# A change to a kernel

A Trainium2 kernel in raw Bass for eight cores. Each change is traced through the code before it is run; then its result is given, and at the end why.

## The reference

~~~python
import math
import jax, jax.numpy as jnp
from jax import lax
import numpy as np
D_MODEL = 1024
BATCH = 8
SEQ = 2048
DEPTH = 4
DEC_BATCH = 128
DEC_SEQ = 8
PAST_LEN = 16384
PAGE_SIZE = 128
N_MIXERS = 2
POOL_WINDOWS = (2, 4, 8, 16)
POOL_GROUPS = len(POOL_WINDOWS)
POOL_GW = D_MODEL // POOL_GROUPS
POOL_MAXW = max(POOL_WINDOWS)
POOL_BUF = POOL_MAXW - 1
GLA_HEADS = 4
GLA_DK = D_MODEL // 2
GLA_DV = D_MODEL
GLA_DKH = GLA_DK // GLA_HEADS
GLA_DVH = GLA_DV // GLA_HEADS
GLA_GATE_RANK = 16
GLA_GATE_TEMP = 16.0
GLA_CHUNK = 32
GLA_IN = 2 * GLA_DK + 2 * GLA_DV + GLA_GATE_RANK
D_FF = ((8 * D_MODEL + 3 * 256 - 1) // (3 * 256)) * 256
N_POOL_LAYERS = (DEPTH + 1) // 2
N_GLA_LAYERS = DEPTH // 2
EPS = 1e-6
kernel_name = "pool_gla_hybrid_decoder_step"
def rmsnorm(x, g):
    xf = x.astype(jnp.float32)
    y = xf * lax.rsqrt(jnp.mean(xf * xf, axis=-1, keepdims=True) + EPS)
    return y.astype(x.dtype) * g
def swiglu(h, w1, w3, w2):
    return (jax.nn.silu(h @ w1) * (h @ w3)) @ w2
def pool_mixer(u, ctx, pos, w_pool, scale):
    B, T, D = u.shape
    ext = jnp.concatenate([jnp.zeros((B, 1, D), u.dtype), ctx.astype(u.dtype), u], axis=1)
    cs = jnp.cumsum(ext.astype(jnp.float32), axis=1)
    lag = jnp.concatenate(
        [cs[:, POOL_MAXW - w:POOL_MAXW - w + T, g * POOL_GW:(g + 1) * POOL_GW]
         for g, w in enumerate(POOL_WINDOWS)], axis=-1)
    sums = (cs[:, POOL_MAXW:] - lag).reshape(B, T, POOL_GROUPS, POOL_GW)
    wins = jnp.array(POOL_WINDOWS, dtype=jnp.int32)
    counts = jnp.minimum(pos[:, None] + 1, wins[None, :]).astype(jnp.float32)
    pooled = sums / counts[None, :, :, None]
    diff = (pooled - u.astype(jnp.float32).reshape(B, T, POOL_GROUPS, POOL_GW)).astype(u.dtype)
    y = jnp.einsum('btgc,gcd->btgd', diff, w_pool).reshape(B, T, D) * scale
    new_ctx = ext[:, -POOL_BUF:]
    return y, new_ctx
def gla_recurrence(q, k, v, log_a, S0):
    B, T, H, _ = q.shape
    C = min(GLA_CHUNK, T)
    n = -(-T // C)
    pad = n * C - T
    def prep(t):
        t = jnp.pad(t.astype(jnp.float32), ((0, 0), (0, pad), (0, 0), (0, 0)))
        return t.reshape(B, n, C, H, t.shape[-1]).transpose(1, 0, 3, 2, 4)
    qs, ks, vs, gs = prep(q), prep(k), prep(v), prep(log_a)
    mask = jnp.tril(jnp.ones((C, C), dtype=bool))[:, :, None]
    def step(S, inp):
        qc, kc, vc, gc = inp
        b = jnp.cumsum(gc, axis=2)
        diff = b[:, :, :, None, :] - b[:, :, None, :, :]
        decay = jnp.exp(jnp.where(mask, diff, -jnp.inf))
        A = jnp.einsum('bhid,bhjd,bhijd->bhij', qc, kc, decay)
        o = jnp.einsum('bhij,bhjv->bhiv', A, vc) + jnp.einsum('bhid,bhdv->bhiv', qc * jnp.exp(b), S)
        b_last = b[:, :, -1:, :]
        S_new = jnp.exp(b_last[:, :, 0, :, None]) * S + jnp.einsum('bhjd,bhjv->bhdv', kc * jnp.exp(b_last - b), vc)
        return S_new, o
    S_fin, os_ = lax.scan(step, S0.astype(jnp.float32), (qs, ks, vs, gs))
    o = os_.transpose(1, 0, 3, 2, 4).reshape(B, n * C, H, -1)[:, :T]
    return o, S_fin
def gla_mixer(u, S0, w_in, w_a2, b_a, norm_w, w_o):
    B, T, _ = u.shape
    proj = u @ w_in
    q = proj[..., :GLA_DK].reshape(B, T, GLA_HEADS, GLA_DKH) * (GLA_DKH ** -0.5)
    k = proj[..., GLA_DK:2 * GLA_DK].reshape(B, T, GLA_HEADS, GLA_DKH)
    v = proj[..., 2 * GLA_DK:2 * GLA_DK + GLA_DV].reshape(B, T, GLA_HEADS, GLA_DVH)
    r = proj[..., 2 * GLA_DK + GLA_DV:2 * GLA_DK + 2 * GLA_DV]
    a_low = proj[..., 2 * GLA_DK + 2 * GLA_DV:]
    log_a = (jax.nn.log_sigmoid((a_low @ w_a2 + b_a).astype(jnp.float32)) / GLA_GATE_TEMP)
    log_a = log_a.reshape(B, T, GLA_HEADS, GLA_DKH)
    o, S = gla_recurrence(q, k, v, log_a, S0)
    o = o * lax.rsqrt(jnp.mean(o * o, axis=-1, keepdims=True) + EPS)
    o = o.astype(u.dtype) * norm_w.reshape(GLA_HEADS, GLA_DVH)
    o = o.reshape(B, T, GLA_DV) * jax.nn.silu(r)
    return o @ w_o, S.astype(S0.dtype)
def trunk(x, pool_ctx, gla_S, pos, norm_mix, norm_ffn, norm_final, pool_w, pool_scale,
          gla_w_in, gla_w_a2, gla_b_a, gla_norm, gla_w_o, ffn_w1, ffn_w3, ffn_w2):
    new_pool, new_gla = [], []
    for i in range(DEPTH):
        h = rmsnorm(x, norm_mix[i])
        j = i // N_MIXERS
        if i % N_MIXERS == 0:
            y, c = pool_mixer(h, pool_ctx[j], pos, pool_w[j], pool_scale[j])
            new_pool.append(c)
        else:
            y, S = gla_mixer(h, gla_S[j], gla_w_in[j], gla_w_a2[j], gla_b_a[j], gla_norm[j], gla_w_o[j])
            new_gla.append(S)
        x = x + y
        x = x + swiglu(rmsnorm(x, norm_ffn[i]), ffn_w1[i], ffn_w3[i], ffn_w2[i])
    return rmsnorm(x, norm_final), jnp.stack(new_pool), jnp.stack(new_gla)
def setup_inputs(seed: int = 0) -> dict:
    key = jax.random.key(seed)
    ks = jax.random.split(key, 20)
    f32 = jnp.float32
    nrm = lambda k, shape, s: jax.random.normal(k, shape, f32) * s
    return {
        "x_prompt": nrm(ks[0], (BATCH, SEQ, D_MODEL), 1.0),
        "x_sample": nrm(ks[1], (DEC_BATCH, DEC_SEQ, D_MODEL), 1.0),
        "state_pool": nrm(ks[2], (N_POOL_LAYERS, DEC_BATCH, POOL_BUF, D_MODEL), 1.0),
        "state_gla": nrm(ks[3], (N_GLA_LAYERS, DEC_BATCH, GLA_HEADS, GLA_DKH, GLA_DVH), 0.3),
        "norm_mix": 1.0 + nrm(ks[4], (DEPTH, D_MODEL), 0.02),
        "norm_ffn": 1.0 + nrm(ks[5], (DEPTH, D_MODEL), 0.02),
        "norm_final": 1.0 + nrm(ks[6], (D_MODEL,), 0.02),
        "pool_w": nrm(ks[7], (N_POOL_LAYERS, POOL_GROUPS, POOL_GW, POOL_GW), POOL_GW ** -0.5),
        "pool_scale": 1.0 + nrm(ks[8], (N_POOL_LAYERS, D_MODEL), 0.1),
        "gla_w_in": nrm(ks[9], (N_GLA_LAYERS, D_MODEL, GLA_IN), D_MODEL ** -0.5),
        "gla_w_a2": nrm(ks[10], (N_GLA_LAYERS, GLA_GATE_RANK, GLA_DK), GLA_GATE_RANK ** -0.5),
        "gla_b_a": nrm(ks[11], (N_GLA_LAYERS, GLA_DK), 0.1),
        "gla_norm": 1.0 + nrm(ks[12], (N_GLA_LAYERS, GLA_DV), 0.02),
        "gla_w_o": nrm(ks[13], (N_GLA_LAYERS, GLA_DV, D_MODEL), GLA_DV ** -0.5),
        "ffn_w1": nrm(ks[14], (DEPTH, D_MODEL, D_FF), D_MODEL ** -0.5),
        "ffn_w3": nrm(ks[15], (DEPTH, D_MODEL, D_FF), D_MODEL ** -0.5),
        "ffn_w2": nrm(ks[16], (DEPTH, D_FF, D_MODEL), D_FF ** -0.5),
    }
def reference(x_prompt, x_sample, state_pool, state_gla, norm_mix, norm_ffn, norm_final, pool_w, pool_scale,
              gla_w_in, gla_w_a2, gla_b_a, gla_norm, gla_w_o, ffn_w1, ffn_w3, ffn_w2):
    B, T = x_prompt.shape[0], x_prompt.shape[1]
    Bs, Ts = x_sample.shape[0], x_sample.shape[1]
    pos_prompt = jnp.arange(T, dtype=jnp.int32)
    pos_sample = PAST_LEN + jnp.arange(Ts, dtype=jnp.int32)
    pool0 = jnp.zeros((N_POOL_LAYERS, B, POOL_BUF, D_MODEL), x_prompt.dtype)
    gla0 = jnp.zeros((N_GLA_LAYERS, B, GLA_HEADS, GLA_DKH, GLA_DVH), jnp.float32)
    y_prompt, new_pool_prompt, new_gla_prompt = trunk(
        x_prompt, pool0, gla0, pos_prompt, norm_mix, norm_ffn, norm_final, pool_w, pool_scale,
        gla_w_in, gla_w_a2, gla_b_a, gla_norm, gla_w_o, ffn_w1, ffn_w3, ffn_w2)
    y_sample, new_pool_sample, new_gla_sample = trunk(
        x_sample, state_pool, state_gla, pos_sample, norm_mix, norm_ffn, norm_final, pool_w, pool_scale,
        gla_w_in, gla_w_a2, gla_b_a, gla_norm, gla_w_o, ffn_w1, ffn_w3, ffn_w2)
    return (y_prompt, y_sample, new_pool_prompt, new_gla_prompt, new_pool_sample, new_gla_sample)
~~~

## The kernel

This version passes the check below. Parts that the changes do not touch are left out, as marked.

~~~python
import contextlib
import collections
import numpy as np
import concourse.bass as bass
import concourse.mybir as mybir
from concourse.bass_utils import run_bass_kernel_spmd
F32 = mybir.dt.float32
BF16 = mybir.dt.bfloat16
AF = mybir.ActivationFunctionType
ALU = mybir.AluOpType
D = 1024
NC8 = 8
NCH = 8
# ... lines 14 to 16 left out
NT = SEQ + NSS * TS
# ... lines 18 to 21 left out
STS = [(0, 512), (512, 512), (1024, 512), (1536, 512), (2048, 128)]
SAMPLE = 4
# ... lines 24 to 27 left out
V_MIX = 0
# ... lines 29 to 33 left out
C_ID = 0
# ... lines 35 to 37 left out
C_IC = 400
NCONST = 460
# ... lines 40 to 42 left out
class Prog:
# ... lines 44 to 51 left out
        self.at = {e: 0.0 for e in self.ENGS}
# ... lines 53 to 57 left out
    def regions(ap):
# ... lines 59 to 77 left out
        if inner_s != 1 or nouter > 64:
            hi = f0 + sum((c - 1) * abs(s) for s, c in free) + 1
# ... lines 80 to 86 left out
        return ap.tensor.name.startswith("ps")
# ... lines 88 to 95 left out
        for lo, hi in ranges:
# ... lines 97 to 113 left out
    def add(self, eng, fn, reads=(), writes=(), is_dma=False, extra=(), took=0.3):
# ... lines 115 to 203 left out
    def finalize(self, nc, stack):
# ... lines 205 to 242 left out
        for ins in allins:
# ... lines 244 to 259 left out
            for k, (sem, val, d) in need_d.items():
# ... lines 261 to 263 left out
                ins.waits.append((sem, val))
# ... lines 265 to 268 left out
            for d in sorted(need_e.values(), key=lambda x: -x.uid):
                if known[d.eng] >= d.semval:
                    continue
                ins.waits.append((self.esem[d.eng], d.semval))
# ... lines 273 to 301 left out
class Step:
    __slots__ = ("fn", "need", "give", "urgent", "lane", "seq", "cells")
    def __init__(self, fn, need=(), give=(), urgent=False, lane=0):
        self.fn = fn
        self.urgent = urgent
        self.need = tuple(need)
        self.give = tuple(give)
        self.lane = lane
        self.seq = None
        self.cells = None
# ... lines 312 to 322 left out
class Ring:
# ... lines 324 to 334 left out
    def pump(self, most=None):
# ... lines 336 to 338 left out
        while most != 0 and self.free and self.todo:
            s = self.free.popleft()
            key, load = self.todo.popleft()
            self.held[key] = (s, load(s))
            most = most - 1 if most is not None else None
    def view(self, key):
        if self.still and key not in self.held:
            load = [f for k, f in self.todo if k == key][0]
# ... lines 347 to 351 left out
    def done(self, key):
        if self.still:
            return
        s, _ = self.held.pop(key)
# ... lines 356 to 360 left out
        for _ in range(k):
# ... lines 362 to 371 left out
def merge(P, banks, rings, counts, main, groups, slack, behind):
# ... lines 373 to 408 left out
    while True:
# ... lines 410 to 423 left out
        if heads:
# ... lines 425 to 429 left out
            if pick is None:
# ... lines 431 to 435 left out
                if cand:
                    t, _, s = min(cand)
# ... lines 438 to 446 left out
def build_program():
# ... lines 448 to 474 left out
    with stack:
        def sb(name, shape, dt):
            return stack.enter_context(nc.sbuf_tensor(name, list(shape), dt))
        xT = sb("xT", [128, NCH, NT], F32)
        hT = sb("hT", [128, NCH, NT], BF16)
# ... lines 480 to 485 left out
        cst = sb("cst", [128, NCONST], F32)
        smk = sb("smk", [128, NSCAN], BF16)
        idb = sb("idb", [128, 128], BF16)
# ... lines 489 to 498 left out
        class Area:
            def __init__(self, at):
                self.at = at
            def take(self, nbytes):
                r = self.at
                self.at += (nbytes + 127) // 128 * 128
                assert self.at <= ARENA_BYTES, self.at
                return r
            def f(self, n):
                o = self.take(4 * n)
                return arena[:, o // 4: o // 4 + n]
            def b(self, n):
                o = self.take(2 * n)
                return arena_b[:, o // 2: o // 2 + n]
# ... lines 513 to 519 left out
        def mm(out, lhsT, rhs, start=True, stop=True):
            k = many(rhs) * (4 if rhs.dtype == F32 else 1)
            return P.add("pe", lambda e: e.matmul(out, lhsT, rhs, start=start, stop=stop),
                         reads=[lhsT, rhs], writes=[out], took=max(k, 128) / 2400.0 + 0.003)
# ... lines 524 to 539 left out
        def tt(eng, out, in0, in1, op):
            return P.add(eng, lambda e: e.tensor_tensor(out, in0, in1, op), reads=[in0, in1], writes=[out],
                         took=dve_us(many(out)))
# ... lines 543 to 546 left out
        def stt(out, in0, scalar, in1, op0, op1):
            reads = [in0, in1] + ([] if isinstance(scalar, (int, float)) else [scalar])
            return P.add("dve", lambda e: e.scalar_tensor_tensor(out, in0, scalar, in1, op0, op1),
                         reads=reads, writes=[out], took=dve_us(many(out)) + 0.03)
        def scan(out, data0, data1, initial, op0, op1):
            reads = [data0, data1] + ([] if isinstance(initial, (int, float)) else [initial])
            return P.add("dve", lambda e: e.tensor_tensor_scan(out, data0, data1, initial, op0, op1),
                         reads=reads, writes=[out], took=dve_us(2 * many(out)))
        def cp(eng, out, in_):
            if eng == "act":
                return act(out, in_, AF.Copy)
            return P.add(eng, lambda e: e.tensor_copy(out, in_), reads=[in_], writes=[out], took=dve_us(many(out)))
        def memset(eng, out, val):
            return P.add(eng, lambda e: e.memset(out, val), writes=[out], took=dve_us(many(out)))
        def dma(q, out, in_):
            k = 1
            for _, c in list(out.ap):
                k *= c
            return P.add(q, lambda e: e.dma_start(out=out, in_=in_), reads=[in_], writes=[out], is_dma=True,
                         took=k * 4 / 220e3)
        def vcol(base, idx):
            return vecs[:, base + idx: base + idx + 1]
        dma("act", cst[:, 0:128], consts_d[:, 0:128])
        dma("act", vecs[:, :], vecs_d)
        dma("act", cst[:, 128:NCONST], consts_d[:, 128:NCONST])
        dma("pool", smk[:, :], scanm_d)
        ident = cst[:, C_ID:C_ID + 128]
        cp("dve", idb[:, :], ident)
# ... lines 575 to 577 left out
        ts1("dve", gnh, gnh, 0.5, ALU.mult)
        for j in range(2):
            ps2 = vecs[:, V_PSC + j * 8:V_PSC + j * 8 + 2]
            ts1("dve", ps2, ps2, 0.5, ALU.mult)
        fring = Ring(P, [s[:, :] for s in fslots])
        gring = Ring(P, [s[:, :] for s in gslots])
        def blocks_of(p):
            sizes = (6, 6, 6, 4) if p == 8 else (6, 8, 8)
            return [(sum(sizes[:i]), g) for i, g in enumerate(sizes)]
        def plan_ffn(p, l):
# ... lines 588 to 591 left out
            def rows(c0, g, m):
                def load(s):
                    v = s[:, 0:g * 256].rearrange("p (k n) -> p k n", k=g)
                    dma("pool", v, w2[l][c0 * 128:(c0 + g) * 128, m * 128:(m + 2) * 128]
                        .rearrange("(k p) n -> p k n", p=128))
                    return v
                return load
            def wide(c0, i):
                def load(s):
                    v = s.rearrange("p (k n) -> p k n", k=2)
                    dma("pool", v, w2[l][(c0 + 2 * i) * 128:(c0 + 2 * i + 2) * 128, :]
                        .rearrange("(k p) n -> p k n", p=128))
                    return v
                return load
            for bi, (c0, g) in enumerate(blocks_of(p)):
                for pr in range(g // 2):
                    fring.plan((p, bi, "w1", pr), cols(w1, c0 + 2 * pr))
                    fring.plan((p, bi, "w3", pr), cols(w3, c0 + 2 * pr))
                if p == 8 and bi == 3:
                    for i in range(g // 2):
                        fring.plan((p, bi, "w2", i), wide(c0, i))
                    continue
                for mp in range(4):
                    fring.plan((p, bi, "w2", mp), rows(c0, g, 2 * mp))
        def plan_gla(p, j):
            wi = w_in[j].rearrange("(k p) n -> p k n", p=128)
            def qk(h):
                def load(s):
                    v = s.rearrange("p (a k n) -> p a k n", a=2, k=8)
                    for a in range(2):
                        dma("pool", v[:, a], wi[:, :, a * 512 + h * 128:a * 512 + (h + 1) * 128])
                    return v
                return load
            def vr(h, base):
                def load(s):
                    v = s.rearrange("p (k n) -> p k n", k=8)
                    dma("pool", v, wi[:, :, base + h * 256:base + (h + 1) * 256])
                    return v
                return load
            def wo(h):
                def load(s):
                    v = s.rearrange("p (k n) -> p k n", k=2)
                    dma("pool", v, w_o[j][h * 256:(h + 1) * 256, :].rearrange("(k p) n -> p k n", p=128))
                    return v
                return load
            for h in range(4):
                gring.plan((p, h, "qk"), qk(h))
                gring.plan((p, h, "v"), vr(h, 1024))
                gring.plan((p, h, "r"), vr(h, 2048))
                gring.plan((p, h, "o"), wo(h))
        def plan_pool(j):
            def load(s):
                v = s.rearrange("p (g k n) -> p g k n", g=4, k=2)
                dma("pool", v, pool_w[j].rearrange("g (k p) n -> p g k n", p=128))
                return v
            gring.plan(("pw", j), load)
        rsn = Count()
        counts = [rsn]
        def norm_stat_steps(t, got, need=(), lane=0, pair=True):
            t0, n = STS[t]
            def sq(c):
                act(hT[:, c:c + 2, t0:t0 + n], xT[:, c:c + 2, t0:t0 + n], AF.Square, scale=1.0 / 32.0)
            def ones(cs):
                for c in cs:
                    mm(got["b"][:, 0:n], onesb[:, :], hT[:, c, t0:t0 + n], start=(c == 0),
                       stop=(c == (3 if pair else NCH - 1)))
# ... lines 658 to 664 stand in the diff
            def s3():
                if pair:
                    got["b"] = banks.get()
                ones(range(0, 4) if pair else range(4, 8))
                rs = rstd[rsn.next() % 2 if lane == 0 else lane % 2]
                act(rs[:, 0:n], got["b"][:, 0:n], AF.Ln, bias=EPS)
                act(rs[:, 0:n], rs[:, 0:n], AF.Exp, scale=-0.5)
                banks.put(got["b"])
                got["rs"] = rs
            return [Step(lambda c=c: sq(c), [("xm",) + k[1:] + (c + 1,) for k in need], lane=lane) for c in (0, 2, 4, 6)] + [
                Step(s2, lane=lane), Step(s3, lane=lane)]
        def weave(body, tail):
            at = len(body) - 4
            out = body[:at + 2]
            for i in range(2):
                out += [tail[i], body[at + 2 + i]]
            return out + tail[2:]
        def norm_steps(t, gbase, need=(), give=(), lane=0, pair=True):
            t0, n = STS[t]
            got = {"rs": rstd[0]}
            def apply(cs):
                for c in cs:
                    stt(hT[:, c, t0:t0 + n], xT[:, c, t0:t0 + n], vcol(gbase, c), got["rs"][:, 0:n],
                        ALU.mult, ALU.mult)
            return norm_stat_steps(t, got, need, lane, pair) + [
                Step(lambda: apply(range(0, 4)), urgent=True, lane=lane),
                Step(lambda: apply(range(4, 8)), give=give, urgent=True, lane=lane)]
        def ffn_steps(p, l, half, tanh):
            tiles = HALVES[half]
            steps = []
            nth = Count()
            counts.append(nth)
            def ab(bi, c0, pr, jj, t, last):
                t0, n = STS[t]
                j = 2 * pr + jj
                cs = slice(jj * 128, (jj + 1) * 128)
                st = {}
                def s1():
                    W1 = fring.view((p, bi, "w1", pr))
                    a = st["a"] = banks.get()
                    for k in range(NCH):
                        mm(a[:, 0:n], W1[:, k, cs], hT[:, k, t0:t0 + n], start=(k == 0), stop=(k == NCH - 1))
                    th = st["th"] = fth[nth.next() % 2]
                    if tanh:
                        act(th[:, 0:n], a[:, 0:n], AF.Tanh, scale=0.5)
                    else:
                        act(th[:, 0:n], a[:, 0:n], AF.Silu)
                        banks.put(a)
                    if last:
                        fring.done((p, bi, "w1", pr))
                def s2():
                    W3 = fring.view((p, bi, "w3", pr))
                    b = banks.get()
                    th = st["th"]
                    if tanh:
                        stt(th[:, 0:n], th[:, 0:n], 1.0, st["a"][:, 0:n], ALU.add, ALU.mult)
                        banks.put(st["a"])
                    for k in range(NCH):
                        mm(b[:, 0:n], W3[:, k, cs], hT[:, k, t0:t0 + n], start=(k == 0), stop=(k == NCH - 1))
                    tt("dve", gb[:, j, HCOL[t]:HCOL[t] + n], th[:, 0:n], b[:, 0:n], ALU.mult)
                    banks.put(b)
                    if last:
                        fring.done((p, bi, "w3", pr))
                need = [("fn", l, t)] if bi == 0 and j == 0 else []
                return [Step(s1, need), Step(s2)]
            def yy(bi, g, m, t, last, give):
                t0, n = STS[t]
                wide = p == 8 and bi == 3
                def s():
                    py = banks.get()
                    ms = slice((m % 2) * 128, (m % 2 + 1) * 128)
                    for j in range(g):
# ... lines 737 to 740 left out
                        mm(py[:, 0:n], wt, gb[:, j, HCOL[t]:HCOL[t] + n], start=(j == 0), stop=(j == g - 1))
                    x = xT[:, m, t0:t0 + n]
                    if tanh:
                        stt(x, py[:, 0:n], 0.5, x, ALU.mult, ALU.add)
                    else:
                        tt("dve", x, py[:, 0:n], x, ALU.add)
                    banks.put(py)
                    if last and wide:
                        if m == NCH - 1:
# ... lines 750 to 753 left out
                return Step(s, give=give)
            blocks = blocks_of(p)
            for bi, (c0, g) in enumerate(blocks):
                final = bi == len(blocks) - 1
                abs_ = {(pr, t): [x for jj in range(2) for x in ab(bi, c0, pr, jj, t, t == tiles[-1] and jj == 1)]
                        for pr in range(g // 2) for t in tiles}
                ys = {(m, t): yy(bi, g, m, t, t == tiles[-1] and (m % 2 == 1),
                                 ([("xm", l, t, m)] + [("x", l, t)] * (m == NCH - 1)) if final else ())
                      for m in range(NCH) for t in tiles}
                if p == 8 and final:
                    for t in tiles:
                        for pr in range(g // 2):
                            steps += abs_[pr, t]
                        steps += [ys[m, t] for m in range(NCH)]
                    continue
                if p == 1 and bi == 0:
                    for t in (0, 1):
                        for pr in range(g // 2):
                            steps += abs_[pr, t]
                        steps += [ys[m, t] for m in range(NCH)]
                    for pr in range(g // 2):
                        steps += abs_[pr, SAMPLE]
                    steps += [ys[m, SAMPLE] for m in range(NCH)]
                    continue
                if bi == 0:
                    order = [(pr, t) for t in tiles for pr in range(g // 2)]
                else:
                    order = [(pr, t) for pr in range(g // 2) for t in tiles]
                for o_ in order:
                    steps += abs_[o_]
                if final:
                    steps += [ys[m, t] for t in tiles for m in range(NCH)]
                else:
# ... lines 787 to 846 stand in the diff
            def grp(g):
                def s():
                    PW = gring.view(("pw", j))
                    for m in range(2):
                        pb = banks.get()
                        for k in range(2):
                            mm(pb[:, 0:n], PW[:, g, k, m * 128:(m + 1) * 128], hT[:, 2 * g + k, t0:t0 + n],
                               start=(k == 0), stop=(k == 1))
                        c = 2 * g + m
                        stt(xT[:, c, t0:t0 + n], pb[:, 0:n], vcol(V_PSC + j * 8, c), xT[:, c, t0:t0 + n],
                            ALU.mult, ALU.add)
                        banks.put(pb)
                return s
            return [Step(grp(g)) for g in range(4)]
        ebn = Count()
        counts.append(ebn)
        def pool_prompt_steps(l, si, need=(), pair=True):
            j = l // 2
            t0, n = STS[si]
            got = {}
            def chunk(c):
                def s():
# ... lines 869 to 899 stand in the diff
            si = SAMPLE
            t0, n = STS[si]
            got = {}
            ES = ESF[:, 16:384].rearrange("p (b n) -> p b n", b=16)
            SW3 = SWN[:, :].rearrange("p (b n) -> p b n", b=16)
            def s0():
                for part, (r0, nr) in enumerate([(0, 128), (128, 112)]):
                    dma("sp", STG[part][0:nr, :], sp_in[j].rearrange("b r d -> (b r) d")[r0:r0 + nr, :])
                dma("sp", nps[j][:, 0:7, :], sp_in[j][:, 8:15, :])
                memset("dve", ESF[:, 0:16], 0.0)
            def ctx(c):
                def s():
                    pc = banks.get()
                    for part, (r0, nr) in enumerate([(0, 128), (128, 112)]):
                        mm(pc[:, r0:r0 + nr], STG[part][0:nr, c * 128:(c + 1) * 128], ident[0:nr, 0:nr])
                    cp("act", ES[:, :, 0:15], pc[:, 0:240].rearrange("p (b r) -> p b r", b=16))
                    banks.put(pc)
                return s
            def chunk(c):
# ... lines 919 to 926 stand in the diff
                        return
                    scan(SWN[:, :], ESF[:, 16:384], ESF[:, 16 - w:384 - w], 0.0, ALU.add, ALU.subtract)
                    stt(hT[:, c, t0:t0 + n].rearrange("p (b t) -> p b t", b=16), SW3[:, :, 15:23], 1.0 / w,
                        ES[:, :, 15:23], ALU.mult, ALU.subtract)
                return s
            def turn(c):
                def s():
                    if c % 4 == 0:
                        got["u"] = banks.get()
                    mm(got["u"][:, (c % 4) * 128:(c % 4 + 1) * 128], USc[:, :], ident)
                    if c % 4 == 3:
                        got["u%d" % (c // 4)] = got["u"]
                return s
            def outs():
                for half in range(2):
                    cp("act", STG[0][:, half * 512:(half + 1) * 512], got["u%d" % half][:, :])
                    banks.put(got["u%d" % half])
                for b in range(NSS):
                    dma("sp", nps[j][b, 7:15, :], STG[0][b * 8:(b + 1) * 8, :])
            steps = [Step(s0, urgent=True)] + norm_stat_steps(si, got, need, pair=pair)
            for c in range(NCH):
                steps += [Step(ctx(c)), Step(chunk(c), urgent=True), Step(turn(c))]
            return steps + pool_mm_steps(j, si) + [Step(outs)]
        def pool_out(j):
            def outp():
# ... lines 952 to 958 stand in the diff
                gring.done(("pw", j))
            return Step(outp)
        def pool_steps(l, half):
            steps = []
            for t in HALVES[half]:
                need = [("x", l - 1, t)] if l > 0 else []
                pair = l + half > 0
                ns = norm_steps(t, V_FFN + l * 8, give=[("fn", l, t)], pair=pair)
                if t == SAMPLE:
                    steps += pool_sample_steps(l, need, pair) + ns
                else:
                    steps += weave(pool_prompt_steps(l, t, need, pair), ns)
            if half == 1:
                steps.append(pool_out(l // 2))
            return steps
        GA = Area(0)
        Ust = GA.f(1024).rearrange("p (h n) -> p h n", h=4)
        ec = GA.f(64).rearrange("p (h t n) -> p h t n", h=4, t=4)
        ecs = GA.f(16)
        e1 = GA.f(512)
        Ep = GA.f(512)
        qtb = [GA.b(512) for _ in range(2)]
        kt = GA.b(512)
# ... lines 982 to 987 left out
        tmpf_o = [GA.take(2048) for _ in range(2)]
        tmpf = [arena[:, o // 4:o // 4 + 512] for o in tmpf_o]
        Sbf = GA.b(1280).rearrange("p (t n) -> p t n", t=5)
        S0f = [GA.f(512).rearrange("p (b n) -> p b n", b=2) for _ in range(3)]
        S0b = [GA.b(512).rearrange("p (b n) -> p b n", b=2) for _ in range(4)]
# ... lines 993 to 995 left out
        def gla_steps(p, l, half):
            j = l // 2
            tiles = HALVES[half]
# ... lines 999 to 1004 left out
            if half == 0:
                steps.append(Step(gate_w, urgent=True, lane=2))
            def alow(t):
                t0, n = STS[t]
                def s():
                    pb = banks.get()
                    for k in range(NCH):
                        mm(pb[0:16, 0:n], WAL[:, k, :], hT[:, k, t0:t0 + n], start=(k == 0), stop=(k == NCH - 1))
                    cp("act", AL[0:16, HCOL[t]:HCOL[t] + n], pb[0:16, 0:n])
                    banks.put(pb)
                return Step(s, lane=2)
            for t in tiles:
                steps += norm_steps(t, V_MIX + l * 8, need=[("x", l - 1, t)], lane=2) + [alow(t)]
            units = [(h, t) for h in range(4) for t in tiles]
            def unit(i):
                h, t = units[i]
                t0, n = STS[t]
                nt = n // 128
                smp = t == SAMPLE
                tg0 = t0 // 128
                first, lastu = t in (0, 2), t == tiles[-1]
                qt = qtb[i % 2]
                mask = cst[:, C_MASK_S:C_MASK_S + 128] if smp else cst[:, C_MASK_P:C_MASK_P + 128]
# ... lines 1028 to 1034 left out
                def g1a():
                    X = B["X"] = banks.get()
                    mm(X[:, 0:n], WA[0:17, h * 128:(h + 1) * 128], AL[0:17, HCOL[t]:HCOL[t] + n])
# ... lines 1038 to 1041 left out
                def g2():
                    scan(e1[:, 0:n], sm, e1[:, 0:n], 0.0, ALU.mult, ALU.add)
                    act(Ep[:, 0:n], e1[:, 0:n], AF.Exp, scale=-1.0 / 16.0)
                    act(e1[:, 0:n], e1[:, 0:n], AF.Exp, scale=1.0 / 16.0)
                    if smp:
                        cp("dve", ecs[:, :], Ep[:, 7:128:8])
                    else:
                        cp("dve", ec[:, h, t, :], Ep[:, 127:512:128])
                def q():
                    b = banks.get()
                    for k in range(NCH):
                        mm(b[:, 0:n], W("qk")[:, 0, k, :], hT[:, k, t0:t0 + n], start=(k == 0), stop=(k == NCH - 1))
                    stt(qt[:, 0:n], b[:, 0:n], scale_q, Ep[:, 0:n], ALU.mult, ALU.mult)
                    banks.put(b)
                def k_():
                    b = banks.get()
                    for k in range(NCH):
                        mm(b[:, 0:n], W("qk")[:, 1, k, :], hT[:, k, t0:t0 + n], start=(k == 0), stop=(k == NCH - 1))
                    tt("dve", kt[:, 0:n], b[:, 0:n], e1[:, 0:n], ALU.mult)
                    banks.put(b)
                    drop("qk")
                def r(c):
                    def s():
                        b = banks.get()
                        for k in range(NCH):
                            mm(b[:, 0:n], W("r")[:, k, c * 128:(c + 1) * 128], hT[:, k, t0:t0 + n],
# ... lines 1068 to 1166 left out
                    def f():
                        for e in es:
                            for i_ in range(2):
                                b_ = 2 * e + i_
                                for c in range(2):
                                    mm(B["O"][c][:, b_ * 8:b_ * 8 + 8], S0b[e % 4][:, i_, c * 128:(c + 1) * 128],
                                       qt[:, b_ * 8:b_ * 8 + 8], start=False, stop=(b_ == NSS - 1))
                            if e < 4:
                                s0b_load(e + 4)
                        if es[-1] == 7:
                            osq()
                    return f
                def eighth(e):
                    def f():
                        Sf = S0f[e % 3]
                        q_ = e // 2
                        Db = banks.get()
                        mm(Db[:, :], khs[32 * q_:32 * q_ + 32, :], vm[32 * q_:32 * q_ + 32, (e % 2) * 2:(e % 2) * 2 + 2, :])
                        tt("dve", Sf, Sf, Db[:, :].rearrange("p (b n) -> p b n", b=2), ALU.add)
                        banks.put(Db)
                        for i_ in range(2):
                            b_ = 2 * e + i_
                            act(Sf[:, i_, :], Sf[:, i_, :], AF.Copy, scale=ecs[:, b_:b_ + 1])
                        dma("sp", ngs[j][2 * e:2 * e + 2, h].rearrange("b d v -> d b v"), Sf)
                        if e + 3 < 8:
                            s0f_load(e + 3)
# ... lines 1193 to 1234 left out
            for i in range(len(U) + 1):
# ... lines 1236 to 1256 left out
                st(Bu.get("g"), urgent=True, lane=BA)
# ... lines 1258 to 1266 left out
                if Bu and Bu["h"] == 3:
                    ns = norm_steps(Bu["t"], V_FFN + l * 8, give=[("fn", l, Bu["t"])], lane=BA)
                    steps.append(ns[0])
# ... lines 1270 to 1274 left out
                st(N.get("g2"), urgent=True, lane=PR)
# ... lines 1276 to 1279 left out
        FA = Area(0)
        ystg = [FA.f(1024) for _ in range(6)]
        dg = FA.f(1024).rearrange("p (c n) -> p c n", c=8)
        rst = [FA.f(32) for _ in range(2)]
        def final_steps(half):
            steps = []
            def gains():
                for c in range(NCH):
                    ts1("dve", dg[:, c, :], ident, vcol(V_FIN, c), ALU.mult)
            if half == 0:
                steps.append(Step(gains))
            def tile(t):
                t0, n = STS[t]
                nt = n // 128
                rs = rst[t % 2]
                got = {}
                def sq(c):
                    act(hT[:, c:c + 2, t0:t0 + n], xT[:, c:c + 2, t0:t0 + n], AF.Square, scale=1.0 / 32.0)
                def stat():
                    b = banks.get()
                    for x in range(nt):
                        for c in range(NCH):
                            mm(b[:, x * 8:x * 8 + 8], hT[:, c, t0 + x * 128:t0 + (x + 1) * 128], onesb[:, 0:8],
                               start=(c == 0), stop=(c == NCH - 1))
                    act(rs[:, 0:nt * 8], b[:, 0:nt * 8], AF.Ln, bias=EPS)
                    act(rs[:, 0:nt * 8], rs[:, 0:nt * 8], AF.Exp, scale=-0.5)
                    banks.put(b)
                def turn(i):
                    x, hf = i // 2, i % 2
                    def s():
                        pb = got[i] = banks.get()
                        for cc in range(4):
                            c = hf * 4 + cc
                            mm(pb[:, cc * 128:(cc + 1) * 128], xT[:, c, t0 + x * 128:t0 + (x + 1) * 128], dg[:, c, :])
                    return s
                def out(i):
                    x, hf = i // 2, i % 2
                    tg = t0 // 128 + x
                    def s():
                        st = ystg[tg % 6]
                        o_ = st[:, hf * 512:(hf + 1) * 512]
                        if hf == 0:
                            act(o_, got[i][:, :], AF.Copy, scale=rs[:, x * 8:x * 8 + 1])
                        else:
                            ts1("dve", o_, got[i][:, :], rs[:, x * 8:x * 8 + 1], ALU.mult)
                            dma("sp", y_out[tg * 128:(tg + 1) * 128, :], st)
                        banks.put(got[i])
                    return s
                early = 6 if t == 3 else 0
                for c in (0, 2, 4, 6):
                    steps.append(Step(lambda c=c: sq(c), [("xm", 3, t, c + 1)]))
                steps.extend(Step(turn(i)) for i in range(early))
                steps.append(Step(stat))
                for i in range(2 * nt):
                    if i >= early:
                        steps.append(Step(turn(i)))
                    steps.append(Step(out(i)))
                    if i == early - 1:
                        steps.extend(Step(turn(k)) for k in range(early, 2 * nt))
                        early = 2 * nt
            for t in HALVES[half]:
                tile(t)
            return steps
        plan_pool(0)
        plan_gla(2, 0)
        plan_gla(3, 0)
        plan_pool(1)
        plan_gla(6, 1)
        plan_gla(7, 1)
        for p in range(1, 9):
            plan_ffn(p, (p - 1) // 2)
        gring.pump(1)
        gring.lend(fring, 4)
        def pump_all():
            if not fring.still:
                fring.pump()
                gring.pump()
        main = [[] for _ in range(10)]
        side = [[] for _ in range(10)]
        for p in range(1, 9):
            main[p] = ffn_steps(p, (p - 1) // 2, (p - 1) % 2, p in (2, 3, 6, 7))
        for p in range(0, 8):
            l, half = p // 2, p % 2
# ... lines 1363 to 1369 stand in the diff
                for c in range(NCH):
                    side[p] += p0[6 + c:7 + c] + more[c * per:(c + 1) * per]
                side[p] += [Step(pump_all, urgent=True)] + p0[14:] + p1[6:]
                side[p] += input_steps(SAMPLE) + p2[:1] + p2[1:]
                continue
            side[p] += pool_steps(l, half) if l % 2 == 0 else gla_steps(p, l, half)
        side[8] = final_steps(0)
        side[9] = final_steps(1)
        flat = [x for m in main for x in m]
        groups = [side[0] + side[1], side[2] + side[3], side[4] + side[5], side[6] + side[7], side[8] + side[9]]
        merge(P, banks, [fring, gring], counts, flat, groups, 0.15, BEHIND)
        P.finalize(nc, stack)
        with nc.Block() as block:
            @block.tensor
            def _(e):
                P.emit("pe", e)
            @block.scalar
            def _(e):
                P.emit("act", e)
            @block.vector
            def _(e):
                P.emit("dve", e)
            @block.gpsimd
            def _(e):
                P.emit("pool", e)
            @block.sync
            def _(e):
                P.emit("sp", e, final=True)
    return nc, P
def _make_consts():
# ... lines 1400 to 1408 left out
    for g in range(4):
        w = 2 << g
        t = np.arange(15)
        c[:, C_IC + g * 15:C_IC + (g + 1) * 15] = (1.0 / np.minimum(t + 1, w)).astype(np.float32)[None, :]
# ... lines 1413 to 1418 left out
def _colvec(v):
    v = np.asarray(v, np.float32).reshape(-1, NCH, 128)
    return np.ascontiguousarray(v.transpose(2, 0, 1).reshape(128, -1))
_CACHE = {}
def kernel(x_prompt, x_sample, state_pool, state_gla, norm_mix, norm_ffn, norm_final, pool_w, pool_scale,
# ... lines 1424 to 1428 left out
    nc, _ = _CACHE["nc"]
# ... lines 1430 to 1438 left out
    for c in range(NC8):
# ... lines 1440 to 1444 left out
        in_maps.append(m)
# ... lines 1446 to 1455 left out
~~~

## The check

Each version is built for the chip and then run in the instruction-level simulator with its race detector on. The run must end, and the outputs must be finite and agree with the reference within bounds. A version can fail by a data race, a semaphore race, a deadlock, NaN or inf, wrong values, a read of memory that it has not written, or a refusal by the build. The simulator fills memory that was never written with NaN and refuses most reads of bytes that still belong to an earlier tile.

## Change 1, to the kernel above

~~~diff
--- before.py
+++ after.py
@@ -658,7 +658,7 @@
             def s2():
                 if pair:
                     lo, hi = hT[:, 0:4, t0:t0 + n], hT[:, 4:8, t0:t0 + n]
-                    tt("pool", lo, lo, hi, ALU.add)
+                    tt("dve", lo, lo, hi, ALU.add)
                     return
                 got["b"] = banks.get()
                 ones(range(0, 4))
@@ -787,60 +787,38 @@
                     steps += [ys[m, t] for m in range(NCH) for t in tiles]
             return steps
         PA = Area(0)
-        EB = [PA.f(528) for _ in range(4)]
-        WB = [PA.f(512) for _ in range(2)]
-        HAL = PA.f(128).rearrange("p (c n) -> p c n", c=8)
-        WL = PA.f(8)
+        EC = PA.f(8 * 544).rearrange("p (c n) -> p c n", c=8)
+        WB = [PA.f(528) for _ in range(2)]
         T15 = PA.f(15)
         STG = [PA.f(1024) for _ in range(2)]
         ESF = PA.f(384)
         SWN = PA.f(368)
         USc = PA.f(128)
-        IA = Area(PA.at)
-        iobuf = STG
-        ihi = [IA.b(1024) for _ in range(2)]
-        ilo = [IA.b(1024) for _ in range(2)]
         IF = Area(PA.at)
-        iobuf4 = STG + [IF.f(1024) for _ in range(2)]
+        iobuf = STG + [IF.f(1024)]
         def input_steps(si):
             t0, n = STS[si]
             steps = []
-            plain = True
             def one(t):
-                io, hi, lo = iobuf[t % 2], ihi[t % 2], ilo[t % 2]
-                if plain:
-                    io = iobuf4[t % 4]
-                def s1():
+                io = iobuf[t % 3]
+                def load():
                     dma("sp", io, xin[t * 128:(t + 1) * 128, :])
-                def conv():
-                    cp("act", hi[:, :], io[:, :])
-                    tt("dve", lo[:, :], io[:, :], hi[:, :], ALU.subtract)
-                def s2():
+                def turn():
                     for half in range(2):
                         pb = banks.get()
                         for cc in range(4):
                             c = half * 4 + cc
-                            if plain:
-                                mm(pb[:, cc * 128:(cc + 1) * 128], io[:, c * 128:(c + 1) * 128], ident)
-                                continue
-                            mm(pb[:, cc * 128:(cc + 1) * 128], hi[:, c * 128:(c + 1) * 128], idb[:, :],
-                               start=True, stop=False)
-                            mm(pb[:, cc * 128:(cc + 1) * 128], lo[:, c * 128:(c + 1) * 128], idb[:, :],
-                               start=False, stop=True)
-                        cp("act" if half == 0 or plain else "dve", xT[:, half * 4:half * 4 + 4, t * 128:(t + 1) * 128],
+                            mm(pb[:, cc * 128:(cc + 1) * 128], io[:, c * 128:(c + 1) * 128], ident)
+                        cp("act", xT[:, half * 4:half * 4 + 4, t * 128:(t + 1) * 128],
                            pb[:, :].rearrange("p (c n) -> p c n", c=4))
                         banks.put(pb)
-                return s1, s2, conv
+                return Step(load, urgent=True), Step(turn)
             pairs = [one(t) for t in range(t0 // 128, (t0 + n) // 128)]
-            ahead = 3 if plain else 2
-            for pr in pairs[:ahead]:
-                steps.append(Step(pr[0], urgent=True))
-            for i, (_, s2, conv) in enumerate(pairs):
-                if not plain:
-                    steps.append(Step(conv))
-                if i + ahead < len(pairs):
-                    steps.append(Step(pairs[i + ahead][0], urgent=True))
-                steps.append(Step(s2))
+            steps += [p[0] for p in pairs[:2]]
+            for i, (_, turn) in enumerate(pairs):
+                if i + 2 < len(pairs):
+                    steps.append(pairs[i + 2][0])
+                steps.append(turn)
             return steps
         def pool_mm_steps(j, t):
             t0, n = STS[t]
@@ -869,31 +847,28 @@
                     w = 2 << (c // 2)
                     rs = got["rs"]
                     en = ebn.next()
-                    Eb = EB[en % 4]
+                    Eb = EC[:, c, :]
                     Wb = WB[en % 2]
-                    if si == 0:
-                        memset("pool", Eb[:, 0:16], 0.0)
-                    else:
-                        cp("pool", Eb[:, 0:16], HAL[:, c, :])
-                    stt(Eb[:, 16:16 + n], xT[:, c, t0:t0 + n], vcol(V_MIX + l * 8, c), rs[:, 0:n],
+                    lo = 33 - w
+                    stt(Eb[:, 32:32 + n], xT[:, c, t0:t0 + n], vcol(V_MIX + l * 8, c), rs[:, 0:n],
                         ALU.mult, ALU.mult)
-                    cp("pool", HAL[:, c, :], Eb[:, n:n + 16])
                     if w == 2:
                         if si == 0:
-                            cp("dve", Eb[:, 15:16], Eb[:, 16:17])
-                        tt("dve", hT[:, c, t0:t0 + n], Eb[:, 15:15 + n], Eb[:, 16:16 + n], ALU.subtract)
-                        return
-                    scan(Wb[:, 0:n], Eb[:, 16:16 + n], Eb[:, 16 - w:16 - w + n],
-                         0.0 if si == 0 else WL[:, c:c + 1], ALU.add, ALU.subtract)
+                            cp("dve", Eb[:, 31:32], Eb[:, 32:33])
+                        tt("dve", hT[:, c, t0:t0 + n], Eb[:, 31:31 + n], Eb[:, 32:32 + n], ALU.subtract)
+                    else:
+                        scan(Wb[:, 0:n + w - 1], Eb[:, lo:32 + n], Eb[:, lo - w:32 + n - w], 0.0, ALU.add, ALU.subtract)
+                        stt(hT[:, c, t0:t0 + n], Wb[:, w - 1:w - 1 + n], 1.0 / w, Eb[:, 32:32 + n], ALU.mult, ALU.subtract)
+                    if si == 0 and w > 2:
+                        g = c // 2
+                        tt("dve", T15[:, :], Wb[:, w - 1:w + 14], cst[:, C_IC + g * 15:C_IC + (g + 1) * 15], ALU.mult)
+                        tt("dve", hT[:, c, 0:15], T15[:, :], Eb[:, 32:47], ALU.subtract)
                     if si < 3:
-                        cp("pool", WL[:, c:c + 1], Wb[:, n - 1:n])
-                    stt(hT[:, c, t0:t0 + n], Wb[:, 0:n], 1.0 / w, Eb[:, 16:16 + n], ALU.mult, ALU.subtract)
-                    if si == 0:
-                        g = c // 2
-                        tt("dve", T15[:, :], Wb[:, 0:15], cst[:, C_IC + g * 15:C_IC + (g + 1) * 15], ALU.mult)
-                        tt("dve", hT[:, c, 0:15], T15[:, :], Eb[:, 16:31], ALU.subtract)
+                        cp("pool", Eb[:, 33 - w:32], Eb[:, n + 33 - w:n + 32])
                 return s
-            return (norm_stat_steps(si, got, need, pair=pair) + [Step(chunk(c), urgent=True) for c in range(NCH)]
+            def clean():
+                memset("dve", EC[:, :, 0:32], 0.0)
+            return ([Step(clean)] * (si == 0) + norm_stat_steps(si, got, need, pair=pair) + [Step(chunk(c), urgent=True) for c in range(NCH)]
                     + pool_mm_steps(j, si))
         def pool_sample_steps(l, need=(), pair=True):
             j = l // 2
@@ -919,8 +894,9 @@
                 def s():
                     w = 2 << (c // 2)
                     rs = got["rs"]
-                    stt(USc[:, :], xT[:, c, t0:t0 + n], vcol(V_MIX + l * 8, c), rs[:, 0:n], ALU.mult, ALU.mult)
-                    cp("pool", ES[:, :, 15:23], USc[:, :].rearrange("p (b t) -> p b t", b=16))
+                    stt(ES[:, :, 15:23], xT[:, c, t0:t0 + n].rearrange("p (b t) -> p b t", b=16), vcol(V_MIX + l * 8, c),
+                        rs[:, 0:n].rearrange("p (b t) -> p b t", b=16), ALU.mult, ALU.mult)
+                    cp("act", USc[:, :].rearrange("p (b t) -> p b t", b=16), ES[:, :, 15:23])
                     if w == 2:
                         tt("dve", hT[:, c, t0:t0 + n].rearrange("p (b t) -> p b t", b=16), ES[:, :, 14:22],
                            ES[:, :, 15:23], ALU.subtract)
@@ -952,7 +928,7 @@
                 for half in range(2):
                     pb = banks.get()
                     for cc in range(4):
-                        mm(pb[0:15, cc * 128:(cc + 1) * 128], HAL[:, half * 4 + cc, 1:16], ident)
+                        mm(pb[0:15, cc * 128:(cc + 1) * 128], EC[:, half * 4 + cc, 529:544], ident)
                     cp("act", STG[1][0:15, half * 512:(half + 1) * 512], pb[0:15, :])
                     banks.put(pb)
                 dma("sp", npp[j], STG[1][0:15, :])
@@ -1363,7 +1339,8 @@
             if p == 0:
                 ps = pool_steps(0, 0)
                 each = 6 + NCH + 4 + 8
-                p0, p1, p2 = ps[:each], ps[each:2 * each], ps[2 * each:]
+                p0, p1, p2 = ps[1:each + 1], ps[each + 1:2 * each + 1], ps[2 * each + 1:]
+                side[p].append(ps[0])
                 side[p] += input_steps(0) + p0[:6] + input_steps(1) + p1[:6]
                 more = [s for si in (2, 3) for s in input_steps(si)]
                 per = (len(more) + 7) // 8
~~~

### Trace

1. Hunks in order.
   - `norm_stat_steps`: the in-place add of the two `hT` halves moves from "pool" to "dve".
   - Arena: `EB`, `HAL`, `WL`, `ihi`, `ilo` go. `EC` (8 x 544 fp32) arrives, `WB` grows to 528, and `iobuf` becomes three buffers.
   - `input_steps`: the dead non-plain path goes and the rotation becomes `t % 3`, two loads ahead.
   - `pool_prompt_steps`: per-chunk rows hold halo and data, the scan is longer with initial 0.0, and there is a new step `clean`.
   - `pool_sample_steps`: the normalised value is written straight into `ES`, then copied to `USc` by "act".
   - `pool_out`: reads `EC[:, c, 529:544]`.
   - `p == 0` driver: slices shift by one.

2. Norm add. `tt("dve", lo, lo, hi, ALU.add)` has SBUF bf16 operands of four chunks by n. Both inputs start at partition 0, so the different-quadrant hang rule in the Trainium skill's VectorE page does not apply. Output and first input are the same bytes at the same positions, and `tt` registers reads and writes for either engine. The next reader is `ones` on "pe", a tracked read of `hT`. This closes.

3. Space. Before, in bytes: EB 8704, WB 4096, HAL 512, WL 128, T15 128, STG 8192, ESF 1536, SWN 1536, USc 512 make 25344. With 8192 for the input buffers the top was 33536. After: EC 17408, WB 4352, T15 128, STG 8192, ESF 1536, SWN 1536, USc 512 make 33664. With 4096 for the third buffer the top is 37760. Growth is 4224 bytes. `ARENA_BYTES` and part of the `GA` list are left out. The printed GA takes alone reach 28544 and the FA ones 28928, so the total cannot be formed. This remains a residual risk of a failing `assert`, not a finding.

4. Input rotation. For tiles 0..3 the order is load0, load1, load2, turn0, load3, turn1, turn2, turn3. load2 uses buffer 2 while 0 and 1 are pending, and load3 uses buffer 0 after turn0 in program order. At the next group, tiles 4 and 5 use buffers 1 and 2, whose old tiles 1 and 2 have already been turned. The sample tile is t = 16, buffer 1, and `pairs[:2]` has one element. The following `s0` DMA into `STG[1]` is issued after turn16. The DMA write and the matmul read are both registered through `P.add`. No tile is overwritten before its turn.

5. Is the longer scan right with initial 0.0? For w = 16, n = 512: `lo` = 17, data0 is columns 17..543 (527 elements), data1 is 1..527 (527), out is `Wb[:, 0:527]` of 528. For w = 4: lo = 29, data0 is 29..543 (515), data1 is 25..539 (515). Element k is the sum of the last w columns ending at lo + k, minus the sum of columns lo - w .. lo - 1. The second term must be zero: columns 1..16 for w = 16, 25..28 for w = 4, 17..24 for w = 8.

6. Who writes those columns? `clean` sets `EC[:, :, 0:32]` to 0.0. The halo copy writes `Eb[:, 33 - w:32]`, columns 17..31, 25..31 or 29..31, so it never touches the required zeros. They stay zero for tiles 1, 2 and 3. Output `Wb[w - 1 + t]` ends at column 32 + t, which is token t. The window is correct.

7. Halo contents. For w = 16 the source is `Eb[:, 529:544]`, the last 15 tokens, landing in 17..31. For w = 2 it is column 543 to column 31. The w = 2 branch no longer returns early, so it reaches this copy. Tile 0 duplicates column 32 into 31 to give difference 0, and the later copy replaces it. Tile 3 skips the copy, and its data in 529..543 survive for `pool_out`. Source and destination do not overlap.

8. First 15 tokens. `Wb[:, w - 1:w + 14]` is 15 elements ending at columns 32..46, times inverse counts at g = c // 2, minus `Eb[:, 32:47]`. The `w > 2` guard excludes the branch without a `Wb` write. This matches min(t + 1, w).

9. Does the Pool copy race with DVE? Tile 1's `stt` writes columns 32..543 after the copy read them, and its scan reads the copied halo. Tile 0's scan reads that halo before it is overwritten. All are same-tensor arena accesses registered with `P.add`. `Eb` is contiguous per partition, and the memset has eight outer rows of 32 with inner step 1, under the `nouter > 64` widening. `WB[en % 2]` reuse is DVE only, within registered accesses.

10. Could `clean` be emitted at a bad time? It has no `need`. At layer 2 it is the first step of `side[4]`, whose arena overlaps GLA buffers. If `merge` opened that group before `side[3]` ended, `Ust` could be zeroed. The body is mostly left out. `final_steps` starts its group with `Step(gains)`, which likewise has no need and writes `dg` in overlapping arena bytes after a GLA group; that gives evidence, through the same `merge` call, that groups do not overlap. At layer 0 it is the first step of all. `side[0]` and `side[1]` share a group, and half 1 starts at si = 2, so no second clean destroys the carried halo.

11. Driver slices. Tile 0 now gives 1 + 6 + 8 + 4 + 8 = 27 steps. `weave` counts from the end, so the extra head does no harm. `ps[0]` is `clean`, `p0` is ps[1:27], `p1` is ps[27:53]. `p0[:6]` are the norm steps, `p0[6 + c]` the chunks, `p0[14:]` the rest. `more` holds 16 steps and per = 2, so all are placed.

12. Sample chunk. `stt` writes `ES[:, :, 15:23]` from 16 x 8 views of `xT` and `rs`, with shapes equal. Columns 0..14 come from `ctx(c)`, so the 368-column scan reads only written bytes plus the zeroed first 16. `cp("act", USc ...)` is SBUF to SBUF, legal for ScalarE, and `turn` reads `USc` afterwards. The value is the same fp32 one as before.

13. `pool_out`: `EC[:, c, 529:544]` is a 128 x 15 operand giving a 15 x 128 output at `pb[0:15]`. The columns are tokens 2033..2047, the required context. It runs after tile 3 in the same group.

14. Weighing. The riskiest new access is the scan's read of columns 33 - 2w..32 - w with initial 0.0; the `clean` memset and the halo copy's lower bound 33 - w close it. What is left is the arena size and the placement of `clean` by unseen `merge` lines. The forecast is a pass.

Verdict before the run: it passes the check (chance of passing: 86 in 100).

### Result

The version passed the check. It also gave the right result on a Trainium2 chip.

## Why change 1 passed

A near version gave wrong values:

~~~text
output 0 (8, 2048, 1024): relative error 1.706e-01 (under 2e-2 is asked for); farthest at (5, 932, 414): -2.445251941680908 for -1.1578943729400635
output 1 (128, 8, 1024): relative error 6.370e-03 (under 2e-2 is asked for); farthest at (124, 1, 551): -0.1042994037270546 for -0.05470259487628937
output 2 (2, 8, 15, 1024): relative error 1.037e-01 (under 2e-2 is asked for); farthest at (1, 2, 2, 371): -0.646716296672821 for 0.10358843952417374
output 3 (2, 8, 4, 128, 256): relative error 1.971e-01 (under 2e-2 is asked for); farthest at (1, 6, 3, 50, 173): -14.456375122070312 for -9.179523468017578
[cut]
~~~

From that version to this one:

~~~diff
--- before.py
+++ after.py
@@ -865,5 +865,5 @@
                         tt("dve", hT[:, c, 0:15], T15[:, :], Eb[:, 32:47], ALU.subtract)
                     if si < 3:
-                        cp("pool", Eb[:, 32 - w:32], Eb[:, n + 32 - w:n + 32])
+                        cp("pool", Eb[:, 33 - w:32], Eb[:, n + 33 - w:n + 32])
                 return s
             def clean():
~~~

The easiest place to break is the pool window's seed. `scan(Wb[:, 0:n + w - 1], Eb[:, lo:32 + n], Eb[:, lo - w:32 + n - w], 0.0, ...)` with `lo = 33 - w` starts from zero, so each result equals the true window minus the sum of columns 33 - 2w to 32 - w. Those columns must hold zero in every tile: 25..28 for w = 4, 17..24 for w = 8, 1..16 for w = 16. `memset("dve", EC[:, :, 0:32], 0.0)` clears them, and the halo copy to `Eb[:, 33 - w:32]` leaves them alone. It carries w - 1 tokens. This rule comes from the code.

The near version copied w tokens, to `Eb[:, 32 - w:32]`. Column 32 - w then held token n - w of the previous tile. The running sum subtracts it once and never restores it, so every window of tiles 1, 2 and 3 with w above 2 is short by that value. For w = 2 the extra column is not read.

The message fits. Output 0 is farthest off at token 932, in tile 1. Output 2 is farthest off at pool layer index 1, downstream of the wrong first layer. Output 1, whose sample path does not use `EC`, stays within bounds at 6.370e-03.

The trace in hindsight. The forecast was right. Steps 5 and 6 decided it: they find that columns 33 - 2w to 32 - w must be zero and that the copy into `Eb[:, 33 - w:32]` misses them, which is exactly what the near version broke. Step 3 left the space total open and step 10 left the placement of `clean` open, its argument from `Step(gains)` being a guess about the left-out body of `merge`. Step 9 also rested on the left-out bodies of `regions` and `add`. The pass settles that the arena fits, that no race was reported, and that the placement of `clean` did no harm; the chip run also gave the right result.

To carry over. When a running-window scan is reseeded with 0.0 and reads a lagged copy of its own buffer, work out which lagged columns must be zero, and check the halo copy's lowest column against them on every tile after the first.
